# A change to a kernel

A Trainium2 kernel in Tile. Each change is traced through the code before it is run; then its result is given, and at the end why.

## The inputs

From the reference program:

~~~python
D_MODEL = 1024
BATCH = 1
SEQ = 256
DEPTH = 2
N_BRANCHES = 4
BRANCH_WIDTH = D_MODEL // N_BRANCHES
MOBA_HEADS = 4
MOBA_HEAD_DIM = BRANCH_WIDTH // MOBA_HEADS
MOBA_BLOCK = 256
MOBA_TOPK = 3
Q_BLOCK = 128
CONV_WIDTH = 3
POOL_WINDOWS = (2, 4, 8, 16)
POOL_GROUP = BRANCH_WIDTH // len(POOL_WINDOWS)
DIFF_HEADS = 4
DIFF_V_DIM = BRANCH_WIDTH // DIFF_HEADS
DIFF_QK_DIM = DIFF_V_DIM // 2
REL_BUCKETS = 32
REL_MAX_DIST = 128
N_ATTN_HEADS = MOBA_HEADS + DIFF_HEADS
N_MIX_SLICES = 10
W_IN_WIDTH = N_MIX_SLICES * BRANCH_WIDTH + N_BRANCHES * D_MODEL
D_FF_DENSE = 2816
N_EXPERTS = 8
TOP_K_EXPERTS = 2
D_FF_EXPERT = 3584
N_DENSE = (DEPTH + 1) // 2
N_MOE = DEPTH // 2
RMS_EPS = 1e-6
SUBLN_EPS = 1e-5
NEG_INF = -1e30
kernel_name = "hybrid_moba_conv_pool_diffattn_moe"
_drawn_inputs = setup_inputs
def setup_inputs(seed: int = 0) -> dict:
    key = jax.random.key(seed)
    ks = jax.random.split(key, 20)
    def nrm(k, shape, scale):
        return jax.random.normal(k, shape, jnp.float32) * scale
    return {
        "x": nrm(ks[0], (BATCH, SEQ, D_MODEL), 1.0),
        "bias_table": nrm(ks[1], (REL_BUCKETS, N_ATTN_HEADS), 0.5),
        "mix_norm_g": 1.0 + nrm(ks[2], (DEPTH, D_MODEL), 0.05),
        "w_in": nrm(ks[3], (DEPTH, D_MODEL, W_IN_WIDTH), D_MODEL ** -0.5),
        "conv_w": nrm(ks[4], (DEPTH, CONV_WIDTH, BRANCH_WIDTH), CONV_WIDTH ** -0.5),
        "pool_w": nrm(ks[5], (DEPTH, len(POOL_WINDOWS), POOL_GROUP, POOL_GROUP), POOL_GROUP ** -0.5),
        "pool_scale": 1.0 + nrm(ks[6], (DEPTH, BRANCH_WIDTH), 0.1),
        "diff_lambda": nrm(ks[7], (DEPTH, 4, DIFF_QK_DIM), 0.1),
        "diff_subln_g": 1.0 + nrm(ks[8], (DEPTH, DIFF_V_DIM), 0.05),
        "branch_proj": nrm(ks[9], (DEPTH, N_BRANCHES, BRANCH_WIDTH, D_MODEL), BRANCH_WIDTH ** -0.5),
        "w_out": nrm(ks[10], (DEPTH, D_MODEL, D_MODEL), D_MODEL ** -0.5),
        "ffn_norm_g": 1.0 + nrm(ks[11], (DEPTH, D_MODEL), 0.05),
        "dense_w1": nrm(ks[12], (N_DENSE, D_MODEL, D_FF_DENSE), D_MODEL ** -0.5),
        "dense_w3": nrm(ks[13], (N_DENSE, D_MODEL, D_FF_DENSE), D_MODEL ** -0.5),
        "dense_w2": nrm(ks[14], (N_DENSE, D_FF_DENSE, D_MODEL), D_FF_DENSE ** -0.5),
        "moe_router": nrm(ks[15], (N_MOE, D_MODEL, N_EXPERTS), D_MODEL ** -0.5),
        "moe_w1": nrm(ks[16], (N_MOE, N_EXPERTS, D_MODEL, D_FF_EXPERT), D_MODEL ** -0.5),
        "moe_w3": nrm(ks[17], (N_MOE, N_EXPERTS, D_MODEL, D_FF_EXPERT), D_MODEL ** -0.5),
        "moe_w2": nrm(ks[18], (N_MOE, N_EXPERTS, D_FF_EXPERT, D_MODEL), D_FF_EXPERT ** -0.5),
        "final_norm_g": 1.0 + nrm(ks[19], (D_MODEL,), 0.05),
    }
def setup_inputs(seed=0):
    import zlib
    import numpy as np
    out = dict(_drawn_inputs(seed))
    spreads = {}
    factors = {}
    for name, (base, spread) in spreads.items():
        noise = np.random.default_rng([zlib.crc32(name.encode()), seed]).standard_normal(out[name].shape)
        drawn = base * np.exp(spread * noise) if base else spread * noise
        out[name] = __import__('jax').numpy.asarray(drawn.astype(out[name].dtype))
    for name, factor in factors.items():
        out[name] = (out[name] * factor).astype(out[name].dtype)
    return out
~~~

## The kernel

This version passes the check below. Parts that the changes do not touch are left out, as marked.

~~~python
import math
from contextlib import ExitStack
import numpy as np
import concourse.bass as bass
import concourse.tile as tile
from concourse import mybir
F32 = mybir.dt.float32
F32R = mybir.dt.float32r
BF16 = mybir.dt.bfloat16
I32 = mybir.dt.int32
U32 = mybir.dt.uint32
AF = mybir.ActivationFunctionType
# ... lines 13 to 16 left out
P = 128
D = 1024
S = 256
KC = D // P
NT = S // P
# ... lines 22 to 24 left out
NE = 8
# ... lines 26 to 29 left out
NEG = -1e30
RMS_EPS = 1e-6
SUBLN_EPS = 1e-5
LAM_INIT = [0.8 - 0.6 * math.exp(-0.3 * i) for i in range(DEPTH)]
EXT = 384
# ... lines 35 to 41 stand in the diff
NMIX = M_CNT + 2 * S
def _consts():
    c = np.zeros((P, NCONST), np.float32)
    c[:, C_U:C_U + P] = np.triu(np.ones((P, P)), 1)
    c[:, C_IOTA:C_IOTA + P] = np.arange(1, P + 1)
# ... lines 47 to 56 left out
def _buckets():
# ... lines 58 to 61 left out
    b = np.where(n < ex, n, np.minimum(large, NBUCKET - 1))
    oh = np.zeros((NBUCKET + 1, EXT), np.float32)
    for m in range(EXT):
        dist = 255 - m
# ... lines 66 to 73 stand in the diff
        self.nsplit = 0
        self.ntake = 0
    def load(self, n=1):
        for _ in range(n):
# ... lines 78 to 110 stand in the diff
    def ahead(self, n, parts=1):
        while self.nsplit < min(self.ntake + n, len(self.specs)):
            self.split(parts)
    def take(self, look=2, parts=1):
        self.ahead(1 + look, parts)
        r = self.made[self.ntake]
        self.made[self.ntake] = None
        self.ntake += 1
        return r
def trunk(tc, x, bias_table, mix_norm_g, w_in, conv_w, pool_w, pool_scale, diff_lambda, diff_subln_g,
          branch_proj, w_out, ffn_norm_g, dense_w1, dense_w3, dense_w2, moe_router, moe_w1, moe_w3,
          moe_w2, final_norm_g, identity, consts, mconsts, onehot, out):
    nc = tc.nc
    ctx = ExitStack()
    with ctx:
        ctx.enter_context(tc.manual_schedule())
        cp = ctx.enter_context(tc.tile_pool(name="cp", bufs=1))
        prec = ctx.enter_context(ExitStack())
        pre = prec.enter_context(tc.tile_pool(name="pre", bufs=1, side="right"))
        dp = ctx.enter_context(tc.tile_pool(name="dp", bufs=1, space=DRAM))
        ps = ctx.enter_context(tc.tile_pool(name="ps", bufs=4, space=PSUM))
        rawp = ctx.enter_context(tc.tile_pool(name="rawp", bufs=RAW_BUFS))
        spl = ctx.enter_context(tc.tile_pool(name="spl", bufs=SPLIT_BUFS))
        np_ = ctx.enter_context(tc.tile_pool(name="np", bufs=2))
        hp = ctx.enter_context(tc.tile_pool(name="hp", bufs=1))
        sm = ctx.enter_context(tc.tile_pool(name="sm", bufs=4))
        def wk(name="wk"):
            return ps.tile([P, 512], F32, name=name, tag="wk")
        def acc(name="acc"):
            return ps.tile([P, 512], F32, name=name, tag="acc")
        mm = nc.tensor.matmul
        def mm3(o, lhs, rhs, first, last):
            mm(o, lhsT=lhs[0], rhs=rhs[0], start=first, stop=False)
            mm(o, lhsT=lhs[0], rhs=rhs[1], start=False, stop=False)
            mm(o, lhsT=lhs[1], rhs=rhs[0], start=False, stop=last)
        def copy_act(o, i):
            nc.scalar.copy(out=o, in_=i)
        xs = cp.tile([P, NT, D], F32, name="xs")
# ... lines 149 to 155 left out
        specs = []
        for l in range(DEPTH):
            specs += [win_spec(l, mix_cols[n]) for n in mix_names]
            for b in branch_order:
                gates = [win_spec(l, 10 * BW + b * D + j * 256) for j in range(4)]
                proj = [branch_proj[l, b].rearrange("(k p) n -> p k n", p=P)]
                specs += proj + gates if b == branch_order[-1] else gates + proj
            wo = w_out[l].rearrange("(k p) n -> p k n", p=P)
            specs += [wo[:, 4 * k:4 * k + 4, n * 512:(n + 1) * 512] for n in range(2) for k in range(2)]
            if l % 2 == 0:
                j = l // 2
                up = [[w[j].rearrange("(k p) n -> p k n", p=P)[:, :, u * 256:(u + 1) * 256] for u in range(FF // 256)]
                      for w in (dense_w1, dense_w3)]
                dn = [dense_w2[j, u * 256:(u + 1) * 256, :].rearrange("(k p) n -> p k n", p=P) for u in range(FF // 256)]
                for u in range(FF // 256 + 1):
                    if u < FF // 256:
# ... lines 172 to 178 stand in the diff
        onesb = cp.tile([P, P], BF16, name="onesb")
        nc.vector.memset(onesb, 1.0)
        warm = cp.tile([P, 8], F32, name="warm")
# ... lines 182 to 190 stand in the diff
        tab = pre.tile([NBUCKET + 1, 8], F32, name="tab")
        pw = pre.tile([P, DEPTH, 2, 64], F32, name="pw")
        dl = pre.tile([P, DEPTH, 4, 32], F32, name="dl")
        rt = cp.tile([P, KC, NE], F32, name="rt")
        def small_loads(oh):
# ... lines 196 to 203 left out
            nc.gpsimd.dma_start(out=dl.rearrange("p l m d -> p (l m d)"),
                                in_=diff_lambda.rearrange("l m d -> (l m d)").partition_broadcast(P))
# ... lines 206 to 211 left out
        upperb = cp.tile([P, P], BF16, name="upperb")
        upad = pre.tile([P, 2, 2 + S], F32, name="upad")
        nc.vector.memset(upad, 0.0)
        ppad = pre.tile([P, 2, 16 + S], F32, name="ppad")
        nc.vector.memset(ppad, 0.0)
        vecs = cp.tile([P, 50], F32, name="vecs")
        sg = cp.tile([P, DEPTH], F32, name="sg")
        neglam = cp.tile([P, DEPTH], F32, name="neglam")
        bias = pre.tile([P, 8, S], F32, name="bias")
        def new_ss():
            return sm.tile([P, 2], F32, name="ss", tag="ss")
        def split_pair(pool, shape, tag, bufs=None):
            return (pool.tile(shape, F32R, name=tag + "h", tag=tag + "h", bufs=bufs),
                    pool.tile(shape, F32R, name=tag + "l", tag=tag + "l", bufs=bufs))
        def keep_warm(n):
# ... lines 227 to 232 stand in the diff
                                 accum_out=ss[:, n:n + 1])
            if n == 0:
                nc.vector.tensor_scalar_add(ss[:, 0:1], ss[:, 0:1], D * RMS_EPS)
        def rstd(ss, r=None):
            v = sm.tile([P, 1], F32, name="v", tag="v")
            nc.vector.tensor_scalar(out=v, in0=ss[:, 1:2], scalar1=ss[:, 0:1], scalar2=1.0 / D, op0=ALU.add,
                                    op1=ALU.mult)
            if r is None:
                r = sm.tile([P, 1], F32, name="r", tag="r")
            nc.gpsimd.tensor_tensor(out=r, in0=v, in1=mhalf[:, 0:1], op=ALU.pow)
# ... lines 243 to 249 stand in the diff
            pt = wk("pt")
            for k in range(4):
                c = slice((4 * b + k) * P, (4 * b + k + 1) * P)
                mm(pt[:, k * P:(k + 1) * P], lhsT=xs[:, t, c], rhs=dg, start=True, stop=True)
            return pt
        def residual(t, n, pt):
            o = xs[:, t, n * 512:(n + 1) * 512]
            nc.vector.tensor_add(o, o, pt)
        class Norm:
            def __init__(self, row, tag):
                self.row = row
                self.hT = split_pair(hp, [P, KC, S], tag)
                self.ss = [new_ss() for _ in range(NT)]
                self.dg = [None] * NT
                self.h = {}
            def part(self, t, n):
                sumsq(t, n, self.ss[t])
                if n == 0:
                    return []
                self.dg[t] = norm_head(self.ss[t])[1]
                return [(5, lambda: self.high(t, 0)), (6, lambda: self.high(t, 1))]
            def part_of(self, t, b):
                return slice(None), slice(4 * b, 4 * b + 4), slice(t * P, (t + 1) * P)
            def high(self, t, b):
                pt = norm_rows(t, self.dg[t], b)
                g = vecs[:, self.row + 4 * b:self.row + 4 * b + 4].unsqueeze(2).to_broadcast([P, 4, P])
                h = pre.tile([P, 4, P], F32, name="h32", tag="h32", bufs=4)
                nc.vector.tensor_mul(h, pt.rearrange("p (k t) -> p k t", k=4), g)
                copy_act(self.hT[0][self.part_of(t, b)], h)
                self.h[t, b] = h
            def low(self, t, b):
                o = self.part_of(t, b)
                nc.vector.tensor_sub(self.hT[1][o], self.h.pop((t, b)), self.hT[0][o])
# ... lines 283 to 346 left out
        def mixer(l, mx, hT, mtag):
# ... lines 348 to 368 left out
            def scores(q, k, os_, kk, c, h):
                maps = len(os_)
                rs = sm.tile([P, 2, 2], F32, name="rs", tag="rs")
# ... lines 372 to 374 left out
                cols = ((0, P, P), (P, P + S, 0))
# ... lines 376 to 380 left out
                for m in range(maps):
                    lg = mx.tile([P, P + S], F32, name="lg", tag="lg", bufs=2)
                    for t, (c0, c1, b0) in enumerate(cols):
                        nc.vector.tensor_tensor_reduce(out=lg[:, c0:c1], in0=pts[m][:, c0:c1], in1=bias[:, h, b0:S],
                                                       scale=-1.0, scalar=3.0e38, op0=ALU.add, op1=ALU.min,
# ... lines 386 to 413 left out
            def a_V(h):
# ... lines 415 to 422 left out
                hi, lo = y[0]
# ... lines 424 to 460 left out
                    on = mx.tile([P, 512], F32, name="on", tag="s2")
# ... lines 462 to 466 left out
            def d_NT():
# ... lines 468 to 474 left out
                hi, lo = [z.rearrange("p c s -> p (c s)") for z in y[3]]
# ... lines 476 to 496 left out
            def pool_mm():
# ... lines 498 to 504 left out
                hi, lo = y[2]
                for c in range(2):
                    sc = vecs[:, 44 + 2 * l + c:45 + 2 * l + c]
# ... lines 508 to 520 left out
            def step():
# ... lines 522 to 549 left out
            for name in mix_names:
# ... lines 551 to 556 left out
                else:
# ... lines 558 to 572 left out
                    else:
                        u[name] = mx.tile([P, 2, S], F32, name=name, tag=name)
                        sc = {"qa": 64 ** -0.5, "qd": 32 ** -0.5}.get(name, 1.0)
# ... lines 576 to 630 left out
            def merged(j):
                dst, hi, lo = mg_at(mg, j), mg_at(mT[0], j), mg_at(mT[1], j)
# ... lines 633 to 676 left out
        def dense_ffn(fp, hT, nxt):
# ... lines 678 to 688 left out
            def down(i, w, t, n):
                c = slice(t * P, (t + 1) * P)
                f = slice(n * 512, (n + 1) * 512)
                gp = gT[i]
                for k in range(2):
                    mm3(ya[t][n], (gp[0][:, k, c], gp[1][:, k, c]), (w[0][:, k, f], w[1][:, k, f]),
                        i == 0 and k == 0, i == NU - 1 and k == 1)
            for i in range(NU):
# ... lines 697 to 708 left out
                if 0 < i < NU - 1:
                    w = st.take(0)
                    for t in range(NT):
                        for n in range(2):
                            down(i - 1, w, t, n)
                    st.ahead(3)
            wl = [st.take(0), st.take(0)]
            for n in range(2):
                for q in range(2):
                    down(NU - 2 + q, wl[q], 0, n)
                residual(0, n, ya[0][n])
                nxt.part(0, n)
            for q in range(2):
                down(NU - 2 + q, wl[q], 1, 0)
            residual(1, 0, ya[1][0])
            nxt.part(1, 0)
            down(NU - 2, wl[0], 1, 1)
            nxt.high(0, 0)
            nxt.high(0, 1)
            down(NU - 1, wl[1], 1, 1)
            nxt.close(1, 1, ya[1][1])
            nxt.last(st.ahead)
# ... lines 731 to 737 stand in the diff
                self.lp = sm.tile([P, NT, NE], F32, name="lp", tag="lp", **one)
                self.lg = sm.tile([P, NT, NE], F32, name="lgr", tag="lgr", **one)
                self.m8 = sm.tile([P, NT, 8], F32, name="m8", tag="m8", **one)
                self.i8 = sm.tile([P, NT, 8], U32, name="i8", tag="i8", **one)
                self.fi = sm.tile([P, NT, 2], F32, name="fi", tag="fi", **one)
                self.oh = [sm.tile([P, NT, NE], F32, name=f"oh{q}", tag=f"oh{q}", **one) for q in range(2)]
                self.mkb = sm.tile([P, NT, NE], BF16, name="mkb", tag="mkb", **one)
# ... lines 745 to 760 stand in the diff
                    c = slice((4 * n + k) * P, (4 * n + k + 1) * P)
                    nc.tensor.transpose(pt[:, k * P:(k + 1) * P], xs[:, t, c], ident)
                xT = self.mp.tile([P, 4, P], F32, name="xT", tag="g", bufs=2)
                for q in range(2):
                    copy_act(xT[:, 2 * q:2 * q + 2, :], pt[:, q * S:(q + 1) * S].rearrange("p (k t) -> p k t", k=2))
                self.xT = xT
            def logits(self, t, n):
                pl = wk("pl")
                for k in range(4):
                    mm(pl[:, 0:NE], lhsT=self.xT[:, k, :], rhs=rt[:, 4 * n + k, :], start=k == 0, stop=k == 3)
                if n == 0:
                    nc.vector.tensor_copy(out=self.lp[:, t, :], in_=pl[:, 0:NE])
                else:
                    nc.vector.tensor_add(self.lg[:, t, :], pl[:, 0:NE], self.lp[:, t, :])
# ... lines 775 to 782 left out
            def place(self, t):
                pp = wk("pp")
                for q in range(t):
                    mm(pp[:, 0:NE], lhsT=onesb, rhs=self.mkb[:, q, :], start=q == 0, stop=False)
                mm(pp[:, 0:NE], lhsT=upperb, rhs=self.mkb[:, t, :], start=t == 0, stop=True)
                return pp
            def placed(self, t, pp):
                nc.vector.scalar_tensor_tensor(out=self.po[:, t, :], in0=pp[:, 0:NE], scalar=1.0,
# ... lines 791 to 797 stand in the diff
                                                scalar1=float(base), scalar2=self.po[:, t, e:e + 1], op0=ALU.add,
                                                op1=ALU.is_equal)
                return self.sel
            def part(self, t, n):
                sumsq(t, n, self.ss[t])
                if n == 0:
                    return [(2, lambda: self.turn(t, 0)), (4, lambda: self.logits(t, 0))]
# ... lines 805 to 817 stand in the diff
                self.part(t, n)
            def last(self, ahead):
                t = NT - 1
# ... lines 821 to 836 stand in the diff
            select = route.select
            def s_(name, shape, dt=F32):
                return sm.tile(shape, dt, name=name, tag=name, bufs=1)
            gt = s_("gt", [P, NT, NE])
            ci = s_("ci", [P, 1], I32)
            def gates():
                de = s_("de", [P, NT, 1])
                nc.vector.tensor_sub(de, m8[:, :, 1:2], m8[:, :, 0:1])
                nc.vector.tensor_mul(de, de, route.r.unsqueeze(2))
# ... lines 846 to 852 left out
                for t in range(NT):
                    nc.vector.tensor_scalar_mul(gt[:, t, :], oh[0][:, t, :], w0[:, t, :])
                    nc.vector.scalar_tensor_tensor(out=gt[:, t, :], in0=oh[1][:, t, :], scalar=w1[:, t, :],
                                                   in1=gt[:, t, :], op0=ALU.mult, op1=ALU.add)
                pp = wk("pc")
                for t in range(NT):
                    mm(pp[:, 0:NE], lhsT=onesb, rhs=route.mkb[:, t, :], start=t == 0, stop=t == NT - 1)
                cf = s_("cf", [P, 1])
                nc.vector.tensor_reduce(out=cf, in_=pp[:, 0:NE], axis=AX.X, op=ALU.max)
                nc.vector.tensor_copy(out=ci, in_=cf)
# ... lines 863 to 888 stand in the diff
                c = slice(q * P, (q + 1) * P)
                for z in range(2):
                    w = mst.take()
                    for k in range(4):
                        kk = 4 * z + k
                        mm3(pt, (xg[z][:, 0, k, c], xg[z][:, 1, k, c]), (w[0][:, k, :], w[1][:, k, :]),
                            kk == 0, kk == KC - 1)
                return pt
            def swi(pa, pb):
                g = mp.tile([P, 512], F32, name="g", tag="g", bufs=2)
# ... lines 899 to 901 left out
            def g_T(g):
                pt = wk("gt")
                for q in range(4):
                    nc.tensor.transpose(pt[:, q * P:(q + 1) * P], g[:, q * P:(q + 1) * P], ident)
                gp = split_pair(mp, [P, 512], "gT", bufs=2)
                copy_act(gp[0], pt)
                nc.vector.tensor_sub(gp[1], pt, gp[0])
                return gp
            def down(yp, gp, i, w, z, ns=range(2)):
                for k in range(2):
                    q = 2 * z + k
                    c = slice(q * P, (q + 1) * P)
                    for n in ns:
                        f = slice(n * 512, (n + 1) * 512)
                        mm3(yp[n], (gp[0][:, c], gp[1][:, c]), (w[0][:, k, f], w[1][:, k, f]),
                            i == 0 and q == 0, i == NB - 1 and q == 3)
            def y_split(ys, yp, n):
                f = slice(n * 512, (n + 1) * 512)
                copy_act(ys[0][:, f], yp[n])
                nc.vector.tensor_sub(ys[1][:, f], yp[n], ys[0][:, f])
            def new_y():
                return split_pair(mp, [P, D], "ys", bufs=1)
            def scatter(e, ys, sT, n, then=None):
                f = slice(n * 512, (n + 1) * 512)
                for t in range(NT):
                    pt = wk("sc")
                    mm(pt, lhsT=sT[:, t, :], rhs=ys[0][:, f], start=True, stop=False)
                    mm(pt, lhsT=sT[:, t, :], rhs=ys[1][:, f], start=False, stop=True)
                    o = xs[:, t, f]
                    nc.vector.scalar_tensor_tensor(out=o, in0=pt, scalar=gt[:, t, e:e + 1], in1=o,
                                                   op0=ALU.mult, op1=ALU.add)
                    if then is not None:
# ... lines 934 to 940 stand in the diff
            pend = None
            for e in range(NE):
                for i in range(NB):
                    if i == 0:
                        yps[e] = [acc("y0"), acc("y1")]
                    pa = up(xg, e % 2)
                    if e == 0 and i == 0:
                        gates()
                    if prev is not None:
                        gp = g_T(prev[2])
                    pb = up(xg, e % 2)
                    g = swi(pa, pb)
                    if e % 2 == 0 and i == 1:
                        sT[e], sT[e + 1] = sel_T(sel, 0), sel_T(sel, 1)
                    if e % 2 == 1 and i == NB - 2 and e + 1 < NE:
                        sel = select((e + 1, e + 2), 0)
                    if e % 2 == 1 and i == NB - 1 and e + 1 < NE:
                        xg = gather(sel)
                    if pend is not None and i == 2:
# ... lines 960 to 971 stand in the diff
                            for n in range(2):
# ... lines 973 to 985 stand in the diff
                for b in range(2):
# ... lines 987 to 996 stand in the diff
                    for w_ in (moe_w1, moe_w3):
                        pt = wk("uo")
                        for z in range(2):
                            t_ = rawp.tile([P, 2048], F32, name="raw", tag="raw")
                            wv = t_.rearrange("p (a b) -> p a b", a=4)
                            nc.sync.dma_start(out=wv, in_=w_[j, e].rearrange("(k p) n -> p k n", p=P)
                                              [:, 4 * z:4 * z + 4, i * 512:(i + 1) * 512])
                            for k in range(4):
                                mm(pt, lhsT=xo[:, 4 * z + k, :], rhs=wv[:, k, :], start=z == 0 and k == 0,
                                   stop=z == 1 and k == 3)
                        ab.append(pt)
                    g = swi(*ab)
                    pt = wk("gt")
                    for q in range(4):
                        nc.tensor.transpose(pt[:, q * P:(q + 1) * P], g[:, q * P:(q + 1) * P], ident)
                    go = mp.tile([P, 512], F32, name="go", tag="g", bufs=2)
                    nc.vector.tensor_copy(out=go, in_=pt)
                    for z in range(2):
                        t_ = rawp.tile([P, 2048], F32, name="raw", tag="raw")
                        wv = t_.rearrange("p (a b) -> p a b", a=2)
                        r0 = i * 512 + z * 256
                        nc.sync.dma_start(out=wv, in_=moe_w2[j, e, r0:r0 + 256, :].rearrange("(k p) n -> p k n", p=P))
                        for n in range(2):
                            f = slice(n * 512, (n + 1) * 512)
                            pt = wk("yo")
                            for k in range(2):
                                q = 2 * z + k
                                mm(pt, lhsT=go[:, q * P:(q + 1) * P], rhs=wv[:, k, f], start=k == 0, stop=k == 1)
# ... lines 1025 to 1028 left out
                for t in range(NT):
                    for n in range(2):
                        f = slice(n * 512, (n + 1) * 512)
                        pt = wk("sc")
                        mm(pt, lhsT=so[:, t * P:(t + 1) * P], rhs=yo[:, f], start=True, stop=True)
                        o = xs[:, t, f]
                        nc.vector.scalar_tensor_tensor(out=o, in0=pt, scalar=gt[:, t, e:e + 1], in1=o,
                                                       op0=ALU.mult, op1=ALU.add)
            top = nc.values_load(ci[0:1, 0:1], min_val=0, max_val=S)
# ... lines 1038 to 1055 stand in the diff
            here, there = tags[l % 2], tags[1 - l % 2]
            with tc.tile_pool(name=f"mx{l}", bufs=1) as mx:
                mT = mixer(l, mx, nxt.hT, there)
            j = l // 2
            if l % 2 == 0:
                with tc.tile_pool(name=f"fp{l}", bufs=1) as fp:
                    nxt = Norm(16 + 8 * l, here)
                    out_proj(mT, nxt, st, st.ahead)
                    hT = nxt.hT
                    nxt = Norm(8 * (l + 1), there)
                    dense_ffn(fp, hT, nxt)
            else:
# ... lines 1068 to 1075 stand in the diff
                    for n in range(len(work) + 1):
                        if n < len(work):
                            e, i = work[n]
                            for w_ in (moe_w1, moe_w3):
                                wv = w_[j, e].rearrange("(k p) n -> p k n", p=P)
                                msp += [wv[:, 4 * z:4 * z + 4, i * 512:(i + 1) * 512] for z in range(2)]
# ... lines 1082 to 1104 stand in the diff
def kernel(**inputs):
    import concourse.bacc as _bacc
    from concourse.bass_utils import run_bass_kernel_spmd as _run
    nc = _bacc.Bacc("TRN2", target_bir_lowering=False, num_devices=1)
    arrays, args = {}, []
    named = [(n, np.ascontiguousarray(inputs[n])) for n in _INS] + [("identity", np.eye(P, dtype=np.float32)), ("consts", _consts()), ("mconsts", _mixer_consts()), ("onehot", _buckets())]
    for name, a in named:
        arrays[f"in_{name}_dram"] = a
        args.append(nc.dram_tensor(f"in_{name}_dram", a.shape, mybir.dt.from_np(a.dtype), kind="ExternalInput").ap())
    args.append(nc.dram_tensor("out_0_dram", (1, S, D), F32, kind="ExternalOutput").ap())
# ... lines 1115 to 1118 left out
~~~

## The check

Each version is built for the chip and then run in the instruction-level simulator with its race detector on. The run must end, and the outputs must be finite and agree with the reference within bounds. A version can fail by a data race, a semaphore race, a deadlock, NaN or inf, wrong values, a read of memory that it has not written, or a refusal by the build. The simulator fills memory that was never written with NaN and refuses most reads of bytes that still belong to an earlier tile. Tile gives a tile its slot at its first write; tiles of one tag take their slots in the order in which the code first writes them, while other ready work may be reordered; a deadlock over slots is found when the kernel is built.

## Change 1, to the kernel above

~~~diff
--- before.py
+++ after.py
@@ -35,7 +35,7 @@
 WARM = 36
 RAW_BUFS = 3
 SPLIT_BUFS = 3
-RAW2_BUFS = 7
+RAW2_BUFS = 8
 C_U, C_IOTA, C_I8 = 0, 128, 256
 NCONST = 264
 M_J, M_CNT = 0, 128
@@ -66,8 +66,8 @@
         oh[b[dist] if dist >= 0 else NBUCKET, m] = 1.0
     return oh
 class Stream:
-    def __init__(self, nc, split_pool, specs, raws):
-        self.nc, self.sp, self.specs, self.raws = nc, split_pool, specs, raws
+    def __init__(self, nc, split_pool, specs, raws, fine=0):
+        self.nc, self.sp, self.specs, self.raws, self.fine = nc, split_pool, specs, raws, len(specs) - fine
         self.made = []
         self.open = None
         self.nraw = 0
@@ -78,33 +78,45 @@
             if self.nraw == len(self.specs):
                 return
             ap = self.specs[self.nraw]
-            pool = self.raws[self.nraw % len(self.raws)]
-            a, b = ap.shape[1], ap.shape[2]
-            t = pool.tile([P, 2048], F32, name="raw", tag="raw")
-            self.nc.sync.dma_start(out=t.rearrange("p (a b) -> p a b", a=a), in_=ap)
+            pool, tag = self.raws[self.nraw % len(self.raws)]
+            a = ap.shape[1]
+            t = pool.tile([P, 2048], F32, name="raw", tag=tag)
+            tv = t.rearrange("p (a b) -> p a b", a=a)
+            step = 1 if self.nraw >= self.fine else a
+            for q in range(0, a, step):
+                self.nc.sync.dma_start(out=tv[:, q:q + step, :], in_=ap[:, q:q + step, :])
             self.made.append((t, a))
             self.nraw += 1
-    def begin(self, parts=1):
-        if self.open is not None or self.nsplit == len(self.specs):
-            return
+    def start(self, parts):
         t, a = self.made[self.nsplit]
         hi = self.sp.tile([P, 2048], F32R, name="whi", tag="whi")
         lo = self.sp.tile([P, 2048], F32R, name="wlo", tag="wlo")
         n = 2048 // parts
-        cols = [slice(q * n, (q + 1) * n) for q in range(parts)]
-        for c in cols:
-            self.nc.scalar.copy(out=hi[:, c], in_=t[:, c])
-        self.open = t, a, hi, lo, cols
+        self.open = t, a, hi, lo, [slice(q * n, (q + 1) * n) for q in range(parts)]
+    def high(self, q):
+        t, a, hi, lo, cols = self.open
+        self.nc.scalar.copy(out=hi[:, cols[q]], in_=t[:, cols[q]])
+    def low(self, q):
+        t, a, hi, lo, cols = self.open
+        self.nc.vector.tensor_sub(lo[:, cols[q]], t[:, cols[q]], hi[:, cols[q]])
+    def done(self):
+        t, a, hi, lo, cols = self.open
+        self.open = None
+        self.made[self.nsplit] = (hi.rearrange("p (a b) -> p a b", a=a), lo.rearrange("p (a b) -> p a b", a=a))
+        self.nsplit += 1
+        self.load(self.nsplit + len(self.raws) - self.nraw)
+    def begin(self, parts=1):
+        if self.open is not None or self.nsplit == len(self.specs):
+            return
+        self.start(parts)
+        for q in range(parts):
+            self.high(q)
     def finish(self):
         if self.open is None:
             return
-        t, a, hi, lo, cols = self.open
-        self.open = None
-        for c in cols:
-            self.nc.vector.tensor_sub(lo[:, c], t[:, c], hi[:, c])
-        self.made[self.nsplit] = (hi.rearrange("p (a b) -> p a b", a=a), lo.rearrange("p (a b) -> p a b", a=a))
-        self.nsplit += 1
-        self.load(self.nsplit + len(self.raws) - self.nraw)
+        for q in range(len(self.open[4])):
+            self.low(q)
+        self.done()
     def split(self, parts=1):
         self.begin(parts)
         self.finish()
@@ -172,7 +184,7 @@
                         specs += [up[0][u], up[1][u]]
                     if u > 0:
                         specs.append(dn[u - 1])
-        st = Stream(nc, spl, specs, [rawp] * RAW_BUFS)
+        st = Stream(nc, spl, specs, [(rawp, "raw")] * RAW_BUFS)
         cst = cp.tile([P, NCONST], F32, name="cst")
         mhalf = cp.tile([P, 8], F32, name="mhalf")
         nc.vector.memset(mhalf, -0.5)
@@ -182,9 +194,10 @@
         nc.scalar.activation(out=warm, in_=mhalf, func=AF.Square)
         ident = cp.tile([P, P], F32, name="ident")
         nc.sync.dma_start(out=ident, in_=identity)
-        vrow = pre.tile([P, P], F32, name="vrow")
+        vrow = cp.tile([40, P], F32, name="vrow")
         nc.sync.dma_start(out=vrow[0:16, :], in_=mix_norm_g.rearrange("l (k p) -> (l k) p", p=P))
         nc.sync.dma_start(out=vrow[16:32, :], in_=ffn_norm_g.rearrange("l (k p) -> (l k) p", p=P))
+        nc.sync.dma_start(out=vrow[32:40, :], in_=final_norm_g.rearrange("(k p) -> k p", p=P))
         st.load(RAW_BUFS)
         vrow2 = pre.tile([18, P], F32, name="vrow2")
         cmx = pre.tile([P, NMIX], F32, name="cmx")
@@ -227,6 +240,10 @@
             pt = wk("kw")
             for _ in range(n):
                 mm(pt[:, 0:P], lhsT=onesb, rhs=onesb, start=True, stop=True)
+        def spread(row, pt):
+            for k in range(4):
+                mm(pt[:, k * P:(k + 1) * P], lhsT=ident[0:40, row + k:row + k + 1].to_broadcast([40, P]), rhs=vrow,
+                   start=True, stop=True)
         def sumsq(t, n, ss):
             junk = np_.tile([P, 512], BF16, name="junk", tag="junk", bufs=1)
             nc.scalar.activation(out=junk, in_=xs[:, t, n * 512:(n + 1) * 512], func=AF.Square,
@@ -243,7 +260,7 @@
             return r
         def norm_head(ss):
             r = rstd(ss)
-            dg = np_.tile([P, P], F32, name="dg", tag="dg")
+            dg = pre.tile([P, P], F32, name="dg", tag="dg", bufs=2)
             nc.vector.tensor_scalar_mul(dg, ident, r)
             return r, dg
         def norm_rows(t, dg, b):
@@ -731,7 +748,7 @@
         class Route:
             def __init__(self, l, mp, gb, tag):
                 self.mp, self.gb = mp, gb
-                self.hn = split_pair(hp, [P, NT, D], tag)
+                self.hn = hp.tile([P, NT, D], F32, name="hn", tag=tag + "h")
                 self.ss = [new_ss() for _ in range(NT)]
                 one = dict(bufs=1)
                 self.r = sm.tile([P, NT], F32, name="rr", tag="rr", **one)
@@ -745,16 +762,10 @@
                 self.po = sm.tile([P, NT, NE], F32, name="po", tag="po", **one)
                 self.sel = None
             def rows(self, t):
-                xn = self.mp.tile([P, D], F32, name="xn", tag=("ysh", "ysl")[t])
                 for n in range(2):
                     f = slice(n * 512, (n + 1) * 512)
-                    nc.vector.scalar_tensor_tensor(out=xn[:, f], in0=xs[:, t, f], scalar=self.r[:, t:t + 1],
-                                                   in1=self.gb[:, f], op0=ALU.mult, op1=ALU.mult)
-                    copy_act(self.hn[0][:, t, f], xn[:, f])
-                return xn
-            def rows_lo(self, t, xn, n):
-                f = slice(n * 512, (n + 1) * 512)
-                nc.vector.tensor_sub(self.hn[1][:, t, f], xn[:, f], self.hn[0][:, t, f])
+                    nc.vector.scalar_tensor_tensor(out=self.hn[:, t, f], in0=xs[:, t, f], scalar=self.r[:, t:t + 1],
+                                                   in1=self.gb[n], op0=ALU.mult, op1=ALU.mult)
             def turn(self, t, n):
                 pt = wk("xt")
                 for k in range(4):
@@ -791,7 +802,7 @@
                                                in1=self.mkb[:, t, :], op0=ALU.add, op1=ALU.mult)
             def select(self, es, base=0, ts=range(NT)):
                 if ts[0] == 0:
-                    self.sel = self.mp.tile([P, NT, 2, P], F32R, name="sel", tag="sel", bufs=1)
+                    self.sel = self.mp.tile([P, NT, 2, P], F32, name="sel", tag="sel", bufs=1)
                 for t in ts:
                     for q, e in enumerate(es):
                         nc.vector.tensor_scalar(out=self.sel[:, t, q, :], in0=cst[:, C_IOTA:C_IOTA + P],
@@ -805,13 +816,11 @@
                 rstd(self.ss[t], self.r[:, t:t + 1])
                 def settle():
                     self.choose(t)
-                    self.xn = self.rows(t)
+                    self.rows(t)
                 def position():
                     pp = self.place(t)
                     self.placed(t, pp)
                     self.select((0, 1), 0, range(t, t + 1))
-                    self.rows_lo(t, self.xn, 0)
-                    self.rows_lo(t, self.xn, 1)
                 return [(2, lambda: self.turn(t, 1)), (4, lambda: self.logits(t, 1)), (5, settle), (7, position)]
             def close(self, t, n, pt):
                 residual(t, n, pt)
@@ -821,16 +830,13 @@
                 keep_warm(WARM)
                 self.turn(t, 1)
                 keep_warm(12)
-                xn = self.rows(t)
+                self.rows(t)
                 self.logits(t, 1)
                 self.choose(t)
                 keep_warm(WARM)
                 pp = self.place(t)
-                self.rows_lo(t, xn, 0)
                 self.placed(t, pp)
                 self.select((0, 1), 0, range(t, t + 1))
-                keep_warm(20)
-                self.rows_lo(t, xn, 1)
         def moe(l, mp, xtag, mst, route):
             j = l // 2
             hn, m8, oh = route.hn, route.m8, route.oh
@@ -863,26 +869,23 @@
             def sel_T(sel, q):
                 pt = wk("st")
                 for t in range(NT):
-                    nc.tensor.transpose(pt[:, t * P:(t + 1) * P], sel[:, t, q, :].bitcast(F32), ident)
+                    nc.tensor.transpose(pt[:, t * P:(t + 1) * P], sel[:, t, q, :], ident)
                 sT = mp.tile([P, NT, P], F32R, name="sT", tag="sT", bufs=4)
                 copy_act(sT, pt[:, 0:S].rearrange("p (t s) -> p t s", t=2))
                 return sT
-            def gather(sel, act=False):
+            def gather(sel):
                 xg = [hp.tile([P, 2, 4, 2 * P], F32R, name="xg", tag=xtag + z) for z in "hl"]
-                for z in range(2):
-                    for b in range(4):
-                        pt = wk("ga")
-                        for c in range(2):
-                            k = 2 * b + c
-                            for t in range(NT):
-                                mm(pt[:, c * S:(c + 1) * S], lhsT=hn[z][:, t, k * P:(k + 1) * P],
-                                   rhs=sel[:, t, :, :], start=t == 0, stop=t == NT - 1)
-                        o = xg[b // 2][:, z, 2 * (b % 2):2 * (b % 2) + 2, :]
-                        i = pt.rearrange("p (c s) -> p c s", c=2)
-                        if act or (b + z) % 2 == 0:
-                            copy_act(o, i)
-                        else:
-                            nc.vector.tensor_copy(out=o, in_=i)
+                for b in range(4):
+                    pt = wk("ga")
+                    for c in range(2):
+                        k = 2 * b + c
+                        for t in range(NT):
+                            mm(pt[:, c * S:(c + 1) * S], lhsT=hn[:, t, k * P:(k + 1) * P],
+                               rhs=sel[:, t, :, :], start=t == 0, stop=t == NT - 1)
+                    hi, lo = [xg[b // 2][:, z, 2 * (b % 2):2 * (b % 2) + 2, :] for z in range(2)]
+                    i = pt.rearrange("p (c s) -> p c s", c=2)
+                    copy_act(hi, i)
+                    nc.vector.tensor_sub(lo, i, hi)
                 return xg
             def up(xg, q):
                 pt = wk("up")
@@ -934,7 +937,7 @@
                         then(t, n)
             sel = route.sel
             mst.ahead(2)
-            xg = gather(sel, True)
+            xg = gather(sel)
             sT = [None] * NE
             yps = [None] * NE
             prev = None
@@ -960,12 +963,15 @@
                         for n in range(2):
                             scatter(*pend, n)
                         pend = None
+                    if e == NE - 1 and i == 4:
+                        gb = [acc("gb"), acc("gb")]
+                        for n in range(2):
+                            spread(32 + 4 * n, gb[n])
                     if prev is not None:
                         end = e == NE - 1 and i == NB - 1
                         for z in range(2):
                             down(yps[prev[0]], gp, prev[1], mst.take((1 - z) if end else 2), z)
                             if end and z == 0:
-                                mst.ahead(2)
                                 ge = g_T(g)
                         if prev[1] == NB - 1:
                             ys = new_y()
@@ -973,13 +979,13 @@
                                 y_split(ys, yps[prev[0]], n)
                             pend = (prev[0], ys, sT[prev[0]])
                     prev = (e, i, g)
-            w = [mst.take(0), mst.take(0, 2)]
+            w = mst.take(0, 4)
             def overflow(e):
                 sel = select((e,), P)
                 pt = wk("st")
                 for t in range(NT):
-                    nc.tensor.transpose(pt[:, t * P:(t + 1) * P], sel[:, t, 0, :].bitcast(F32), ident)
-                so = mp.tile([P, S], F32, name="so", tag="so")
+                    nc.tensor.transpose(pt[:, t * P:(t + 1) * P], sel[:, t, 0, :], ident)
+                so = np_.tile([P, S], F32, name="so", tag="junk", bufs=1)
                 nc.vector.tensor_copy(out=so, in_=pt[:, 0:S])
                 yo = mp.tile([P, D], F32, name="yo", tag="ysh")
                 xo = mp.tile([P, KC, P], F32, name="xo", tag="ysl")
@@ -987,10 +993,9 @@
                     pt = wk("go")
                     for c in range(4):
                         k = 4 * b + c
-                        for z in range(2):
-                            for t in range(NT):
-                                mm(pt[:, c * P:(c + 1) * P], lhsT=hn[z][:, t, k * P:(k + 1) * P], rhs=sel[:, t, 0, :],
-                                   start=z == 0 and t == 0, stop=z == 1 and t == NT - 1)
+                        for t in range(NT):
+                            mm(pt[:, c * P:(c + 1) * P], lhsT=hn[:, t, k * P:(k + 1) * P], rhs=sel[:, t, 0, :],
+                               start=t == 0, stop=t == NT - 1)
                     nc.vector.tensor_copy(out=xo[:, 4 * b:4 * b + 4, :], in_=pt.rearrange("p (c s) -> p c s", c=4))
                 for i in range(NB):
                     ab = []
@@ -1038,18 +1043,53 @@
             with tc.If(top > P):
                 for e in range(NE):
                     overflow(e)
-            e, ys = NE - 1, new_y()
+            e = NE - 1
             ss = [new_ss() for _ in range(NT)]
-            def part(t, n):
-                sumsq(t, n, ss[t])
-            for z in range(2):
+            yp = yps[e]
+            ys = new_y()
+            xt = hp.tile([P, NT, D], F32, name="xt", tag=xtag + "h")
+            def last_down(n, w, q):
+                c = slice(q * P, (q + 1) * P)
+                mm3(yp[n], (ge[0][:, c], ge[1][:, c]), (w[0][:, q, :], w[1][:, q, :]), q == 0 and NB == 1, q == 3)
+            for q in range(4):
+                last_down(0, w, q)
+            mst.start(4)
+            wn = [z.rearrange("p (a b) -> p a b", a=4) for z in mst.open[2:4]]
+            for q in range(2):
+                mst.high(q)
+                mst.low(q)
+                last_down(1, wn, q)
+            y_split(ys, yp, 0)
+            for q in range(2, 4):
+                mst.high(q)
+                mst.low(q)
+            scatter(e, ys, sT[e], 0, lambda t, n: sumsq(t, n, ss[t]))
+            for q in range(2, 4):
+                last_down(1, wn, q)
+            y1 = mp.tile([P, 512], F32, name="y1", tag="g", bufs=2)
+            copy_act(y1, yp[1])
+            for t in range(NT):
+                nc.vector.tensor_mul(xt[:, t, 0:512], xs[:, t, 0:512], gb[0])
+            sc = []
+            for t in range(NT):
+                pt = wk("sc")
+                mm(pt, lhsT=sT[e][:, t, :].bitcast(F32), rhs=y1, start=True, stop=True)
+                sc.append(pt)
+            rs = []
+            for t in range(NT):
+                o = xs[:, t, 512:1024]
+                nc.vector.scalar_tensor_tensor(out=o, in0=sc[t], scalar=gt[:, t, e:e + 1], in1=o,
+                                               op0=ALU.mult, op1=ALU.add)
+                sumsq(t, 1, ss[t])
+            for t in range(NT):
+                rs.append(rstd(ss[t]))
+            for t in range(NT):
+                nc.scalar.activation(out=xt[:, t, 0:512], in_=xt[:, t, 0:512], func=AF.Copy, scale=rs[t])
+                nc.vector.scalar_tensor_tensor(out=xt[:, t, 512:1024], in0=xs[:, t, 512:1024], scalar=rs[t],
+                                               in1=gb[1], op0=ALU.mult, op1=ALU.mult)
                 for n in range(2):
-                    down(yps[e], ge, NB - 1, w[z], z, range(n, n + 1))
-                    if z == 1:
-                        y_split(ys, yps[e], n)
-            scatter(e, ys, sT[e], 0, part)
-            scatter(e, ys, sT[e], 1, part)
-            return ss
+                    f = slice(n * 512, (n + 1) * 512)
+                    (nc.scalar, nc.sync)[n].dma_start(out=out[0, t * P:(t + 1) * P, f], in_=xt[:, t, f])
         hk = [None]
         tags = ("hA", "hB")
         for l in range(DEPTH):
@@ -1068,8 +1108,12 @@
                 prec.close()
                 with (tc.tile_pool(name="raw2", bufs=RAW2_BUFS, reuse_waits="tile") as raw2,
                       tc.tile_pool(name="mp", bufs=1) as mp):
-                    gb = mp.tile([P, D], F32, name="gb", tag="gb")
-                    nc.gpsimd.dma_start(out=gb, in_=ffn_norm_g[l].partition_broadcast(P))
+                    gb = []
+                    for n in range(2):
+                        pt = wk("gb")
+                        spread(16 + 8 * l + 4 * n, pt)
+                        gb.append(mp.tile([P, 512], F32, name="gb", tag=("gTh", "gTl")[n], bufs=2))
+                        copy_act(gb[n], pt)
                     msp = []
                     NB = FE // 512
                     work = [(e, i) for e in range(NE) for i in range(NB)]
@@ -1082,23 +1126,15 @@
                         if n > 0:
                             e, i = work[n - 1]
                             wv = moe_w2[j, e, i * 512:(i + 1) * 512, :].rearrange("(k p) n -> p k n", p=P)
-                            msp += [wv[:, 2 * z:2 * z + 2, :] for z in range(2)]
-                    mst = Stream(nc, spl, msp, [raw2] * RAW2_BUFS + [rawp] * RAW_BUFS)
+                            if n == len(work):
+                                msp += [wv[:, :, z * 512:(z + 1) * 512] for z in range(2)]
+                            else:
+                                msp += [wv[:, 2 * z:2 * z + 2, :] for z in range(2)]
+                    mst = Stream(nc, spl, msp, [(raw2, "raw")] * RAW2_BUFS + [(hp, here + "l")] + [(rawp, "raw")] * RAW_BUFS, 2)
                     mst.load(len(mst.raws))
                     route = Route(l, mp, gb, here)
                     out_proj(mT, route, mst, mst.ahead)
-                    gb = mp.tile([P, D], F32, name="gb", tag="gb")
-                    nc.gpsimd.dma_start(out=gb, in_=final_norm_g.partition_broadcast(P))
-                    ss = moe(l, mp, there, mst, route)
-                    rs = [rstd(s) for s in ss]
-                    xt = hp.tile([P, NT, D], F32, name="xt", tag=here + "h")
-                    for t in range(NT):
-                        xn = xt[:, t, :]
-                        for n in range(2):
-                            f = slice(n * 512, (n + 1) * 512)
-                            nc.vector.scalar_tensor_tensor(out=xn[:, f], in0=xs[:, t, f], scalar=rs[t],
-                                                           in1=gb[:, f], op0=ALU.mult, op1=ALU.mult)
-                            (nc.sync, nc.scalar)[n].dma_start(out=out[0, t * P:(t + 1) * P, f], in_=xn[:, f])
+                    moe(l, mp, there, mst, route)
 _INS = ["x", "bias_table", "mix_norm_g", "w_in", "conv_w", "pool_w", "pool_scale", "diff_lambda", "diff_subln_g",
         "branch_proj", "w_out", "ffn_norm_g", "dense_w1", "dense_w3", "dense_w2", "moe_router", "moe_w1", "moe_w3",
         "moe_w2", "final_norm_g"]
~~~

### Trace

1. Hunks, in order.
 - `RAW2_BUFS` goes 7 to 8, adding 8 KiB.
 - `Stream` gains `fine`, (pool, tag) pairs, and `start/high/low/done`.
 - `vrow` moves to `cp` as [40, P], with rows 32:40 from `final_norm_g`.
 - `spread` is new; `dg` moves from `np_` to `pre`.
 - `hn` becomes one F32 tile in tag `here+"h"`; `rows` reads `gb[n]`, and `rows_lo` goes.
 - `sel` becomes F32, and `gather` does one product, then hi and lo.
 - `acc("gb")` is taken at e=7, i=4; one look-ahead goes.
 - `w = mst.take(0, 4)`; `so` moves to tag `junk`; `xt` moves to `xtag+"h"`; the tail is rewritten.
 - `gb` is made by matmul in tags `gTh/gTl`; the last two `msp` specs become column halves; tag `here+"l"` joins the raws.

2. Stream counts. NB=7 gives 56 work items and 336 specs: trip 0 has 4, trip n has 4+6(n-1) onward, and trip 56 has 334 and 335. `len(specs) - fine` = 334, so only those two are loaded by four DMAs of [P, 1, 512], which together cover 2048 columns. For `st`, `fine` = 0 puts the threshold at the length, so its loads stay single. In trip 55, up take 331 has look 2 and splits through 333; down takes 332 and 333 follow. `mst.take(0, 4)` splits 334. `mst.start(4)` then opens `made[335]`, loaded long before because `done` loads to nsplit+12. `mst.open[2:4]` is hi, lo. Column quarter q is row chunk q under `a=4`, and each is written by `high(q)` and `low(q)` before `last_down(1, wn, q)`.

3. Raw slots. The ring has 8+1+3 = 12 entries: 0-7 raw2, 8 `hBl`, 9-11 `rawp`. At l=1, `here` = hB and `there` = hA. `hBl` held the low half of the mixer's hT, whose readers stand before `mst.load`. `Route` now takes only `hBh`, so nothing else competes. Load 20 reaches `hBl` only after spec 8 is split. The size is 2048×4 = 8 KiB, like the others.

4. Does an unread raw tile block `overflow`? 335 % 12 = 11 is in `rawp`, and its readers `mst.high(q)`/`mst.low(q)` come after the `If`, whereas the old code split it before. `overflow` asks for `rawp` tag `raw` repeatedly. The three latest holders are 333, 334 and 335; 333 and 334 are fully read before the `If`, so two slots are free. Slots are given from the free ones at first write, and each overflow tile is read by the matmuls right after it, so two slots suffice. A strictly rotating allocator would reach 335's slot and deadlock. This closes on allocation from free slots, with some doubt remaining.

5. PSUM `acc`, 4 slots. yps[6] and yps[7] occupy all four. At e=7, i=4 `gb` needs two; yps[6] was last read by `y_split` at e=7, i=0, where `prev[1] == NB - 1`. yps[7] stays live for the tail and `gb` takes yps[6]'s pair. No later `acc` exists. `wk` in the tail holds two `sc` at most, with four slots.

6. Spread. `lhsT` is [40, 128], a broadcast column of the identity, and `rhs` is `vrow` [40, 128]. Output chunk k is row `row+k` on all partitions. Row 16+8+4n is `ffn_norm_g[1]`; 32+4n is `final_norm_g`. All 40 rows are written by three DMAs. `vrow` now lives in `cp`, so the read after `prec.close()` is covered. The four `start=True` products occupy disjoint columns and accumulate nothing afterwards. By the Trainium skill's PSUM page `first_mm` clears bits, not data, so the earlier chunks survive.

7. `gb` of the route: tags `gTh` and `gTl`, 2 KiB each, as [P, 512] F32. `rows` reads them by the end of `last`; `g_T` first asks for these tags in trip 1 and has a second slot. `dg` in `pre`: `norm_head` is printed only under `Norm`, and the route uses `rstd`, so no printed use follows `prec.close()`.

8. Gather. `hn` F32 with one-hot F32 `sel` selects rows; `copy_act(hi, i)` rounds and `tensor_sub(lo, i, hi)` has one PSUM input. Both operands are F32 consistently; `sel_T` drops the bitcast because `sel` is F32 now. In `overflow` only q=0 of `sel` is written and only q=0 is read. `so` is 1 KiB in `junk`, whose tile is 512×2 = 1 KiB.

9. Tail. `last_down` has first False (NB=7) and last at q=3, continuing the groups in yp[0] and yp[1]. Does `mm3` on chunk q match the weights? `ge` columns q*P and weight rows chunk q agree with the `(k p)` view. `y_split(ys, yp, 0)` follows all of yp[0]; `scatter` n=0 reads only ys columns 0:512. y1 reads yp[1] after q=3, and its matmul pairs F32 with sT bitcast to F32. `xt` in `hAh` follows the last `up` read of xg[0]. `xt` columns 0:512 get xs·gb[0] after that scatter, then scale by `rs`; columns 512:1024 get the fused form. Each vector instruction has at most one PSUM tensor (`gb[1]`, `gb[0]`, `sc` or `yp[0]`). `sumsq` for n=0 and n=1 both precede `rstd`. The ACT scale is a [P, 1] operand, which the skill's ScalarE page allows.

10. Space in the MoE phase, bytes per partition. cp: xs 8192, cst 1056, ident 512, vrow 512, onesb 256, upperb 256, rt 256, vecs about 224, small about 128: 11392. rawp 24576, spl 49152, np junk 1024, hp 32768, raw2 65536. mp: sel 2048, sT 4096, g 4096, gT 8192, ys 8192 = 26624. Sum 211072 against about 208 KiB leaves about 1,700 for `sm`. Its printed tags are four-slot ss, v, r, rs at 128 each, and about sixteen single ones of 32 to 64, near 1.3 KiB. Old equivalents were raw2 57344, mp 31744 with `gb` and `so`, np 2048: the net growth is about 2.5 KiB. Left-out lines hold any further tags, so the total cannot be finished; the printed part fits.

11. Weighing. Values, shapes and orders closed in steps 2, 3 and 5 to 9. The riskiest new access is the raw tile of spec 335 held in `rawp` across the `If`, closed by two other `rawp` slots being free; next is the narrow space margin. Neither is shown to fail, so the forecast is a pass.

Verdict before the run: it passes the check (chance of passing: 73 in 100).

### Result

The version deadlocked.

~~~text
DeadlockException: Deadlock detected!
Tile raw_13990 (needed by I-13958, BassTileConditionalBlock from kernel.py::1043) is waiting for a slot of tag 'raw' (without tag= or offset=, a tile's tag is its name) of pool 'rawp' (bufs=3); only 1 of that tag's slots is held (by raw_13696), but this control-flow block can't start until as many are free as its body uses.
If the tiles on a line above must be live at the same time, raise bufs= for their tag or give some of them another tag.
  line 1151, in kernel: with tile.TileContext(nc) as tc:
~~~

## Trying a fix

The message says that the block opened by `with tc.If(top > P):` needs slots of `raw` in `rawp`, and that `raw_13696` holds one of the three. `overflow` writes more than three such tiles, so the block needs all three free before it starts; step 4 weighed slots one by one inside it and wrongly settled for two. The holder is spec 335: 335 % 12 = 11, the last `rawp` entry. `w = mst.take(0, 4)` splits only 334, while 335 is first read by `mst.high(q)` after the block. Deferring that split set the fault off. The repair must keep 335 out of `rawp`. Entry 11 can be the one `here + "l"` slot, a tag that the printed block never uses; the late, chunked split then stays.

~~~diff
--- before.py
+++ after.py
@@ -1131,5 +1131,5 @@
                             else:
                                 msp += [wv[:, 2 * z:2 * z + 2, :] for z in range(2)]
-                    mst = Stream(nc, spl, msp, [(raw2, "raw")] * RAW2_BUFS + [(hp, here + "l")] + [(rawp, "raw")] * RAW_BUFS, 2)
+                    mst = Stream(nc, spl, msp, [(raw2, "raw")] * RAW2_BUFS + [(rawp, "raw")] * RAW_BUFS + [(hp, here + "l")], 2)
                     mst.load(len(mst.raws))
                     route = Route(l, mp, gb, here)
~~~

Entries 8 to 10 become `rawp` and entry 11 `hBl`. Specs 332, 333 and 334 then hold `rawp` and are split before the block, so its three slots come free; 335 waits in `hBl`, reloaded after 323 is split. The ring keeps 12 entries and the space is unchanged. The first `hBl` load now queues behind the `rawp` loads, which wait only for `st` splits. A race or wrong value that the deadlock hid remains the larger risk. Chance of passing: 83 in 100.

The patched version passed the check.

The pass shows the build's deadlock gone, though it was not run on a chip. The patch cures the fault and keeps the change's parts; the specs are still loaded in the same order, and only the slots behind ring entries 8 to 11 change. "Deferring that split set the fault off" is half: in the old ring of ten, 335 % 10 = 5 is `raw2`, so the new ring was needed too. "The repair must keep 335 out of `rawp`" is too strict: splitting 335 before the block would also free its slot, at the price of the late split. "Wait only for `st` splits" rests on left-out `out_proj`. A list ending in `raw2` would also keep 335 out of `rawp`; it was not run.

## Why change 1 failed

A `tc.If` is scheduled as one unit, and by the message it starts only when enough slots for its body are free together. Under `tc.manual_schedule()`, a tile read only after the block cannot free its slot first. Before the change the last two specs were split ahead of the `If`: 334 by the `mst.ahead(2)` that the change removes, 335 by `mst.take(0, 2)`.

On a chip. The build stops while the instructions are being ordered, so no program exists and nothing reaches a chip.

The trace in hindsight. Step 4 went wrong, on the right tile. It assumed that tiles inside the block are given slots one at a time, as outside it. The two printed `t_ = rawp.tile(...)` lines in `overflow`, `RAW_BUFS = 3`, and `mst.start(4)` below the `If` show the conflict. Its closing "rotating allocator" worry looked at slot order, which does not matter here.

Step 11 repeated the closure and ranked this risk first. Step 2's counts and step 10's sums recount correctly. The trace named no second fault, and the patched version met none; the narrow space margin was not what stopped the build.

To carry over. When a change leaves a pooled tile held across a `tc.If`, whether by a later last read or by a move to another pool or tag, count the slots that the block's body uses of that pool and tag. For the tiles that the body first writes they must all be free before the block starts, so where the order is fixed, as under `tc.manual_schedule()`, a tile held across it and not used in it deadlocks the build if the body needs its slot.
